# A change to a kernel

A Trainium2 kernel in raw Bass. Each change is traced through the code before it is run; then its result is given, and at the end why.

## The inputs

From the reference program:

~~~python
D_MODEL = 2048
BATCH = 1
SEQ = 256
DEPTH = 1
GRID_W = 64
D_ATTN = D_MODEL // 2
HEAD_DIM = 128
N_ATTN_HEADS = D_ATTN // HEAD_DIM
WIN_R = 8
WIN_C = 16
D_REC = D_MODEL - D_ATTN
REC_BLOCKS = 8
REC_BLOCK_W = D_REC // REC_BLOCKS
CONV_W = 4
C_RG = 8.0
D_IN_PROJ = 3 * D_ATTN + 2 * D_REC
D_FF = -(-8 * D_MODEL // (3 * 256)) * 256
D_PLE = 256
EPS = 1e-6
NEG_INF = -1e9
GLA_HEADS = 4
GLA_DK = 64
GLA_DV = 128
GLA_GATE_RANK = 16
GLA_TAU = 16.0
GLA_CHUNK = 64
DIL_HEADS = 12
DIL_PATTERNS = ((128, 1), (512, 4), (2048, 16))
ROPE_THETA = 500000.0
ROPE_DIM = HEAD_DIM // 4
MASK_VALUE = -1e30
PEER_HEADS = 8
PEER_NKEYS = 128
PEER_NEXPERTS = PEER_NKEYS * PEER_NKEYS
PEER_QDIM = 256
PEER_TOPK = 16
PEER_TOKEN_BLOCK = 128
GLA_QK_W = GLA_HEADS * GLA_DK
GLA_V_W = GLA_HEADS * GLA_DV
DIL_W = DIL_HEADS * HEAD_DIM
MIX_W = GLA_V_W + DIL_W
IN_SPLITS = (GLA_QK_W, GLA_QK_W, GLA_V_W, GLA_GATE_RANK, GLA_GATE_RANK, GLA_V_W, DIL_W, DIL_W, DIL_W)
IN_W = sum(IN_SPLITS)
def setup_inputs(seed=0):
    out = dict(first_inputs(seed))
    for name, value in second_inputs(seed + 1).items():
        if name != "x":
            out[name + "_2"] = value
    return out
def setup_inputs(seed=0):
    import zlib
    import numpy as np
    out = dict(_drawn_inputs(seed))
    spreads = {}
    factors = {'rpb': 4.123,
     'b_rg_a': 8.0,
     'b_rg_i': 8.0,
     'g_attn_out': 3.862,
     'g_rec_out': 3.746,
     'g_mix_post': 2.938,
     'g_ffn_pre': 3.043,
     'g_ffn_post': 3.99,
     'g_ple_pre': 7.586,
     'g_ple_post': 4.067,
     'norm1_g_2': 5.567,
     'gla_up_f_2': 3.262,
     'gla_bias_f_2': 6.991,
     'gla_up_b_2': 3.577,
     'gla_bias_b_2': 7.076,
     'gla_out_g_2': 25.692,
     'q_norm_g_2': 8.0,
     'k_norm_g_2': 8.0,
     'norm2_g_2': 33.68}
    for name, (base, spread) in spreads.items():
        noise = np.random.default_rng([zlib.crc32(name.encode()), seed]).standard_normal(out[name].shape)
        drawn = base * np.exp(spread * noise) if base else spread * noise
        out[name] = jnp.asarray(drawn.astype(out[name].dtype))
    for name, factor in factors.items():
        out[name] = (out[name] * factor).astype(out[name].dtype)
    return out
~~~

## The kernel

This version passes the check below. Parts that the changes do not touch are left out, as marked.

~~~python
import numpy as np
import concourse.bass as bass
from concourse import mybir
from contextlib import ExitStack
F32 = mybir.dt.float32
F32R = mybir.dt.float32r
U32 = mybir.dt.uint32
BF16 = mybir.dt.bfloat16
ALU = mybir.AluOpType
ACT = mybir.ActivationFunctionType
AX = mybir.AxisListType
P = 128
T = 256
TT = T // P
D = 2048
KB = D // P
# ... lines 17 to 26 left out
NKEY = 128
PIECE = 1024
STAGES = [("in1", 80), ("out1", 32), ("ffn", 176), ("down", 88), ("gate", 32), ("in2", 96),
          ("out2", 32), ("query", 32), ("peer_down", 256), ("peer_up", 256)]
# ... lines 31 to 36 left out
def after(name, pieces):
    return 4 * ROUND0[name] + pieces
# ... lines 39 to 51 left out
def shape_constants():
# ... lines 53 to 60 left out
    half = 16
    inv = np.float32(500000.0) ** (-np.arange(half, dtype=np.float32) / np.float32(half))
    ang = (np.arange(T, dtype=np.float32)[:, None] * inv[None, :]).astype(np.float32)
    put("cos", np.cos(ang).reshape(TT, P, half).transpose(1, 0, 2))
    put("sin", np.sin(ang).reshape(TT, P, half).transpose(1, 0, 2))
# ... lines 66 to 79 left out
def build(nc, stream, cols, cons, band, dil, x, rpb, w_gates, gains, p_t, w_proj, w_gd, up_fb,
          qk_gain, sub_keys, spill, out):
    ctx = ExitStack()
    with ctx:
# ... lines 84 to 104 left out
        W_AT = RING_AT + 40960
        assert base + W_AT + 131072 <= nc.sbuf_usable_end, (base, nc.sbuf_usable_end)
        xx = place("xx", [P, KB, 2, T], X_AT, F32R)
        xh, xl = xx[:, :, 0, :], xx[:, :, 1, :]
# ... lines 109 to 125 left out
        hi_done, unit_used, half_used = sem("hi_done"), sem("unit_used"), sem("half_used")
        lo_done = [sem(f"lo_done{k}") for k in range(4)]
        free_d, free_a = sem("free_d"), sem("free_a")
# ... lines 129 to 153 left out
        gate_summed, up_summed, down_summed = (sem(n) for n in (
            "gate_summed", "up_summed", "down_summed"))
# ... lines 156 to 236 left out
        wgd = place("wgd", [P, KB, 32], GZ + 28672)
        wgd_h = place("wgd_h", [P, KB, 32], GZ + 28672 + 2048, F32R)
        wgd_l = place("wgd_l", [P, KB, 32], GZ + 28672 + 4096, F32R)
# ... lines 240 to 251 left out
        qry_t = place("qry_t", [P, KB, T], W2_AT)
        keys_t = place("keys_t", [P, KB, NKEY], W2_AT + 16384)
# ... lines 254 to 270 left out
        gm = place("gm", [P, NKEY, T], W_AT)
        GATE0 = 48
# ... lines 273 to 276 left out
        def gated_before(j):
            return HOTS * min(max(j - GATE0, 0), GROUPS)
# ... lines 279 to 304 left out
        def t_bank(b):
            return ps[:, b, 0:T]
        def both_sums(b):
            return ps[:, b, :].rearrange("p (a t) -> p t a", a=2)
        def expert_sum(j):
            return ps[:, 6, (j % 2) * T:(j % 2) * T + T]
        def inc_at(d, c, half):
            nth = 1 if (d, c) in ((0, 2), (1, 1)) else 0
            return ps[:, 4 + c % 2 + 2 * nth, half * T:(half + 1) * T]
# ... lines 314 to 318 left out
        def _(sp):
# ... lines 320 to 324 left out
            with sp.Fori(1, ROUNDS) as i:
                for k in range(4):
                    sp.wait_ge(lo_done[k], i * 2)
                    sp.dma_start(raw[:, k, :], stream[bass.ds(i * 4 + k, 1)].rearrange(
# ... lines 329 to 336 left out
        def _(pool):
            def take_lo(i, k, first):
                pool.wait_ge(hi_done, i * 4 + (k + 1))
                for half, used in enumerate((half_used, unit_used)):
                    if not (first and k < 2):
                        pool.wait_ge(used, i * 4 + (k - 1))
                    n = slice(half * NCH, (half + 1) * NCH)
# ... lines 344 to 348 left out
            with pool.Fori(1, ROUNDS) as i:
# ... lines 350 to 352 left out
        def _(act):
# ... lines 354 to 357 left out
            def take_hi(i, k, first=False):
                if isinstance(i, int) and (i, k) in ahead:
                    return
                act.wait_ge(loaded[k], i * 16 + 16)
                if not first:
                    act.wait_ge(unit_used, i * 4 + (k - 3))
# ... lines 364 to 368 left out
            def x_split(n, gain, *kbs):
                for kb in kbs:
                    act.wait_ge(tr_done, 16 * n + kb + 1)
                    nc.scalar.activation(xh[:, kb, :], tr_slot(kb % 8), ACT.Copy,
                                         scale=col(gain, kb)).then_inc(x_hi, 1)
# ... lines 374 to 439 left out
            def gelu():
                act.wait_ge(yg_ready, 2)
                nc.scalar.activation(yg[:], yg[:], ACT.Gelu_apprx_tanh).then_inc(free_a, 8)
# ... lines 443 to 474 left out
            def mo_split(branch):
                act.wait_ge(mo_ready, 1 + branch)
                src, to, kb0 = ((xc, xrec[:, :, 0, :], 8), (attn_t, xh, 0))[branch]
# ... lines 478 to 522 left out
            def post_squares(name):
                ends = OUT1_ENDS if name == "out1" else [22 * (c + 1) for c in range(4)]
                a0 = {"out1": 8, "down": 56}[name]
                def squares(where):
                    pair = where % 2
                    act.wait_ge(unit_used, after(name, ends[where]))
                    if where >= 2:
                        act.wait_ge(free_a, a0 + where - 1)
                    for tt in range(TT):
                        ins = nc.scalar.activation(ps[:, 4 + 2 * pair + tt, :],
                                                   ps[:, 2 * pair + tt, :],
                                                   ACT.Square, accum_out=st(SSP + 4 * tt + where))
                    ins.then_inc(free_a, 1)
# ... lines 536 to 550 left out
            def silu(f, s):
                act.wait_ge(gate_summed, f + 1)
                act.wait_ge(prod_done, f - 1) if not isinstance(f, int) or f >= 2 else None
                nc.scalar.activation(sil[:, s, :], t_bank(4 + 2 * s), ACT.Silu).then_inc(free_a, 1)
            def ffn_pair(f0, r, first=False, last=False):
                for k in range(4):
                    take_hi(r, k)
                if not first:
# ... lines 559 to 565 left out
            ffn_pair(0, r0, first=True)
            ffn_pair(2, r0 + 2)
            with act.Fori(2, FB // 2 - 1) as i:
# ... lines 569 to 574 left out
            for c in range(4):
                with act.Fori(0, 5) as i:
# ... lines 577 to 595 left out
            def sigmoids(c):
                act.wait_ge(unit_used, after("gate", 8 * c + 8))
# ... lines 598 to 604 left out
                ins.then_inc(free_a, 1)
# ... lines 606 to 647 left out
            def silu_r():
                act.wait_ge(unit_used, after("in2", 24))
# ... lines 650 to 653 left out
                ins.then_inc(free_a, 1)
            def qk_squares(c):
                act.wait_ge(unit_used, after("in2", 32 + 8 * c))
# ... lines 657 to 663 left out
                ins.then_inc(free_a, 1)
# ... lines 665 to 689 left out
            for kb in range(4):
                act.wait_ge(g_pe, 8 + kb)
                nc.scalar.activation(xg[:, kb, 0, :], tr_slot(kb), ACT.Copy, scale=col("g_gla", kb))\
                    .then_inc(x_hi, 1)
            def att_hi(s):
                u = ATT0 + s
                if s < ATT_PIECES:
                    take_hi(ROUND0["in2"] + u // 4, u % 4)
            def head_hi(h):
                act.wait_ge(at_o, HEADS1 + h + 1)
                nc.scalar.activation(xq[:, h, 0, :], ps[:, 7, 0:T], ACT.Copy).then_inc(x_hi, 1)
            exps, copy_turned = attend(HEADS1, HEADS2, at2, dil_sb)
            att_hi(4)
            att_hi(5)
            att_hi(6)
            exps(0)
            for h in range(HEADS2):
                if h + 1 < HEADS2:
                    exps(h + 1)
                copy_turned(h)
                att_hi(7 + 2 * h)
                head_hi(h)
                att_hi(8 + 2 * h)
            att_hi(ATT_PIECES - 1)
            nc.scalar.activation(st(WARM), ones[:, 0:1], ACT.Sqrt)
            with act.Fori(4, 8) as i:
                for k in range(4):
                    take_hi(i + ROUND0["out2"], k)
            for c in range(3):
                x_squares(4, c)
            take_ahead(ROUND0["query"], 0, 1)
            x_squares(4, 3)
            x_root(4)
            norm(4, "g_n2", "query")
            act.dma_start(keys_t[:], sub_keys).then_inc(got_keys, 16)
            act.dma_start(spill, hx[:]).then_inc(spilled, 16)
            with act.Fori(2, 8) as i:
# ... lines 727 to 739 stand in the diff
                    to = gm[:, j, n:T] if isinstance(j, int) else \
                        gm[:, bass.ds(j, 1), :].rearrange("p a t -> p (a t)")
# ... lines 742 to 763 stand in the diff
            r0 = ROUND0["peer_up"]
            act.wait_ge(gated_done, GROUPS)
            def hidden_hi(i, k, half=0):
                j = i * 4 + (k - half * NKEY)
                h = gm[:, j, :] if isinstance(j, int) else \
                    gm[:, bass.ds(j, 1), :].rearrange("p a t -> p (a t)")
                nc.scalar.activation(hg_h[:, k, :], h, ACT.Copy).then_inc(hh_done, 1)
            take_ahead(r0, 0, 1)
            act.wait_ge(unit_used, after("peer_down", 255))
# ... lines 773 to 779 stand in the diff
            def up_round(i, half=0):
                for k in range(4):
                    act.wait_ge(unit_used, i * 4 + after("peer_up", k - 3))
                    hidden_hi(i, k, half)
                    take_hi(i + r0, k)
            act.wait_ge(act_gated, 127 - GATE0)
            with act.Fori(1, 32) as i:
                up_round(i)
            with act.Fori(32, 64) as i:
                up_round(i, half=1)
        @block.vector
        def _(dve):
            chain = Chain(dve, dch)
            link = chain.link
            V = nc.vector
            def x_rest(n, gain, *kbs):
                for kb in kbs:
                    dve.wait_ge(x_hi, 16 * BUILD[n] + kb + 1)
                    V.scalar_tensor_tensor(out=xl[:, kb, :], in0=tr_slot(kb % 8),
                                           scalar=col(gain, kb), in1=xh[:, kb, :].bitcast(F32),
                                           op0=ALU.mult, op1=ALU.subtract).then_inc(x_lo, 1)
            def x_scale(n, rows):
                dve.wait_ge(ss_done, 8 * n + 8)
                link(V.tensor_reduce(st(SS, 2), st(SSP, 8).rearrange("p (a b) -> p a b", a=2),
                                     AX.X, ALU.add))
                V.tensor_scalar(st(MS, 2), st(SS, 2), 1.0 / D, EPS, ALU.mult, ALU.add)\
                    .then_inc(ms_done, 1)
                dve.wait_ge(rms_done, n + 1)
                V.reciprocal(st(RX, 2), st(RT, 2)).then_inc(rx_done, 1)
                dve.wait_ge(rx_done, n + 1)
                if rows is None:
                    return
                for tt in range(TT):
# ... lines 813 to 825 left out
            x_rest(0, "g_mix", *range(KB))
            x_scale(0, 0)
            chain.inc(V.tensor_scalar(st(RXS, 2), st(RX, 2), SCALE, None, ALU.mult))
            def block_sum(b, to):
                dve.wait_ge(unit_used, after("in1", max(2 * b + 2, 8)))
                return V.tensor_reduce(to, both_sums(b % 4), AX.X, ALU.add)
            for n in range(8):
                block_sum(n, t_bank(4 + n % 4)).then_inc(free_d, 1)
                dve.wait_ge(free_d, n + 1)
                link(V.tensor_tensor(xr[:, n, 2:258], t_bank(4 + n % 4), rbc[:], ALU.mult))
# ... lines 836 to 888 left out
            def v_copy(c):
                dve.wait_ge(unit_used, after("in1", 40 + 8 * c))
# ... lines 891 to 926 left out
            dve.wait_ge(free_a, 8)
# ... lines 928 to 930 left out
            def attend(n0, heads, slots, bias_of, times):
                s_sb, p_sb_, pt = slots
                def first(h):
# ... lines 934 to 951 left out
                    V.tensor_reduce(st(NM + 2 * (h % 4), 2), s_sb[:, h % 2], AX.X, ALU.max,
# ... lines 953 to 971 left out
                return first, second
# ... lines 973 to 1003 left out
            first, second = attend(0, HEADS1, at1, lambda h: bias[:, h], None)
# ... lines 1005 to 1008 left out
            first(0)
# ... lines 1010 to 1014 left out
            first(1)
# ... lines 1016 to 1019 left out
            for h in range(2, HEADS1):
# ... lines 1021 to 1025 left out
                first(h)
# ... lines 1027 to 1039 left out
            def post_mean(squared=None):
                link(V.tensor_reduce(st(SS, 2), st(SSP, 8).rearrange("p (a b) -> p a b", a=2),
                                     AX.X, ALU.add))
# ... lines 1043 to 1046 left out
            def post_chunks(name, n):
                dve.wait_ge(got_gain, 16 * (n + 1))
                for c in range(4):
                    dve.wait_ge(free_a, {"out1": 8, "down": 56}[name] + c + 1)
# ... lines 1051 to 1060 left out
            def post(n, frees, gain, rows, scaled=False):
# ... lines 1062 to 1081 left out
                x_rest(n + 1, gain, *range(6, KB))
# ... lines 1083 to 1086 left out
            def hidden(f, s, first=False):
                dve.wait_ge(unit_used, after("ffn", 8) if first else f * 4 + after("ffn", 2))
                V.tensor_reduce(t_bank(4 + 2 * s), both_sums(2 * s), AX.X, ALU.add)\
                    .then_inc(gate_raw, 1)
                dve.wait_ge(gate_raw, f + 1)
                V.tensor_tensor(t_bank(4 + 2 * s), t_bank(4 + 2 * s), rbc[:], ALU.mult)\
                    .then_inc(gate_summed, 1)
                if not first:
                    dve.wait_ge(unit_used, f * 4 + after("ffn", 4))
                V.tensor_reduce(t_bank(5 + 2 * s), both_sums(2 * s + 1), AX.X, ALU.add)\
                    .then_inc(up_summed, 1)
                dve.wait_ge(free_a, f + 13)
                dve.wait_ge(up_summed, f + 1)
                V.tensor_tensor(prod[:, s, :], t_bank(5 + 2 * s), sil[:, s, :], ALU.mult)\
                    .then_inc(prod_done, 1)
                dve.wait_ge(prod_done, f + 1)
                V.tensor_copy(hid_h[:, bass.ds(f, 1), :].rearrange("p a t -> p (a t)")
                              if not isinstance(f, int) else hid_h[:, f, :], prod[:, s, :])\
                    .then_inc(hid_hi, 1)
                dve.wait_ge(hid_hi, f + 1)
                V.tensor_tensor(hid_l[:, bass.ds(f, 1), :].rearrange("p a t -> p (a t)")
                                if not isinstance(f, int) else hid_l[:, f, :], prod[:, s, :],
                                (hid_h[:, bass.ds(f, 1), :].rearrange("p a t -> p (a t)")
                                 if not isinstance(f, int) else hid_h[:, f, :]).bitcast(F32),
# ... lines 1111 to 1114 left out
            with dve.Fori(1, FB // 2) as i:
# ... lines 1116 to 1120 left out
            for c in range(4):
                dve.wait_ge(free_a, 60 + c + 1)
# ... lines 1123 to 1143 left out
            dve.wait_ge(unit_used, after("in2", 8))
            for b in range(4):
                V.tensor_reduce((qa_t, ka_t)[b // 2][:, b % 2, :], both_sums(b), AX.X, ALU.add)\
# ... lines 1147 to 1174 left out
            def n_copy(n, to):
                dve.wait_ge(unit_used, after("in2", 16 + 8 * n))
# ... lines 1177 to 1180 left out
            def qk_chunk(c):
                dve.wait_ge(free_a, 66 + c)
                n_copy(2 + c, lambda tt: qk_n[c // 3][:, tt, (c % 3) * NCH:(c % 3 + 1) * NCH])
            def qk_reduce(c):
                dve.wait_ge(free_a, 66 + c)
                for tt in range(TT):
                    ins = V.tensor_reduce(st(SSQ + 24 * (c // 3) + 12 * tt + 4 * (c % 3), 4),
                                          sqt[:, tt, :].rearrange("p (h e) -> p h e", e=HD),
                                          AX.X, ALU.add)
# ... lines 1190 to 1257 left out
            def states(d):
                dve.wait_ge(g_pe, 5 + d)
                for n in range(3):
                    c = n if d == 0 else 3 - n
                    for half in range(2):
                        at, m = inc_at(d, c, half), 2 * d + half
                        for hd in range(2):
                            rows = slice(64 * hd, 64 * hd + 64)
                            add = at[rows, hd * P:(hd + 1) * P]
                            new = state[rows, d, n, half, :]
                            if n == 0:
                                ins = V.tensor_copy(new, add)
                            else:
                                ins = V.scalar_tensor_tensor(
                                    out=new, in0=state[rows, d, n - 1, half, :],
                                    scalar=small[rows, GDEC + 4 * m + c:GDEC + 4 * m + c + 1],
                                    in1=add, op0=ALU.mult, op1=ALU.add)
                            if (n, half, hd) != (2, 1, 1):
# ... lines 1276 to 1295 left out
            link(V.tensor_reduce(st(GSS, 8), g3[:].rearrange("p a (b e) -> p (a b) e", e=HD),
                                 AX.X, ALU.add))
# ... lines 1298 to 1309 left out
            for kb in range(4):
                dve.wait_ge(x_hi, 80 + kb + 1)
                V.scalar_tensor_tensor(out=xg[:, kb, 1, :], in0=tr_slot(kb), scalar=col("g_gla", kb),
                                       in1=xg[:, kb, 0, :].bitcast(F32), op0=ALU.mult,
# ... lines 1314 to 1323 left out
            first, second = attend(HEADS1, HEADS2, at2, lambda h: dil_sb[:, 0], dil_sb[:, 1])
            first(0)
            for h in range(HEADS2):
                second(h)
                if h:
                    head_out2(h - 1)
                if h + 1 < HEADS2:
                    first(h + 1)
                if h == 2:
                    n_copy(9, lambda tt: vn[:, tt, NCH:2 * NCH])
                if h == 6:
                    n_copy(10, lambda tt: vn[:, tt, 2 * NCH:3 * NCH])
            head_out2(HEADS2 - 1)
            for c in range(4):
                dve.wait_ge(unit_used, after("out2", (15, 16, 24, 32)[c]))
                for tt in range(TT):
                    v = hx[:, tt, c * NCH:(c + 1) * NCH]
                    ins = V.tensor_tensor(v, ps[:, 2 * ((c + 1) % 2) + tt, :], v, ALU.add)
                    if tt == 0:
                        chain.inc(ins)
                ins.then_inc(h_new, 1)
            x_scale(4, None)
            def xn_chunk(c):
                f = slice(c * NCH, (c + 1) * NCH)
                for tt in range(TT):
                    ins = V.tensor_scalar(xn[:, tt, f], hx[:, tt, f], st(RX + tt), None, ALU.mult)
                    if tt == 0:
                        chain.inc(ins)
                ins.then_inc(xn_done, 1)
            xn_chunk(0)
            xn_chunk(1)
            x_rest(4, "g_n2", 0, 1, 2, 3)
            xn_chunk(2)
            x_rest(4, "g_n2", 4, 5)
            xn_chunk(3)
            x_rest(4, "g_n2", *range(6, KB))
            for b in range(KB):
# ... lines 1361 to 1366 stand in the diff
                dve.wait_ge(key_scores, tt + 1)
                for r in lists:
                    chain.inc(V.max(top[:, r, 0:8], lists[r]))
                chain.wait()
                for r in lists:
# ... lines 1372 to 1384 stand in the diff
            cand_v = cand[:].rearrange("p n (a b) -> p n a b", b=16)
            link(V.tensor_tensor(cand_v, pairs_ps[:, :, 0, :].unsqueeze(3).to_broadcast([P, 16, 16, 16]),
# ... lines 1387 to 1405 stand in the diff
            chain.wait()
            chain.inc(V.tensor_scalar(pos_a[:], pos[:], 4, None, ALU.logical_shift_right))
            link(V.tensor_scalar(pos_b[:], pos[:], 15, None, ALU.bitwise_and))
# ... lines 1409 to 1428 stand in the diff
            V.tensor_copy(j_t[:], ps[:, 5, 0:T])
            V.tensor_copy(gate_t[:, :, 0], ps[:, 6, 0:T]).then_inc(gate_split, 1)
            for part in range(2):
                dve.wait_ge(gate_split, 2 * part + 1)
                V.tensor_tensor(gate_rest[:], gate_rest[:] if part else ps[:, 6, 0:T],
                                gate_t[:, :, part], ALU.subtract).then_inc(gate_split, 1)
# ... lines 1435 to 1441 stand in the diff
                chain.inc(V.tensor_tensor(
                    hot_i[:], iota_ps.unsqueeze(1).to_broadcast([P, HOTS, P]),
                    i_t[:, tokens_of(m)].unsqueeze(2).to_broadcast([P, HOTS, P]), ALU.is_equal))
                for n in range(HOTS):
                    t = HOTS * m + n
                    ins = V.scalar_tensor_tensor(
                        out=hot_j[:, n], in0=iota_ps.unsqueeze(1).to_broadcast([P, 3, P]),
                        scalar=j_t[:, t:t + 1],
                        in1=gate_t[:, t, :].unsqueeze(2).to_broadcast([P, 3, P]),
                        op0=ALU.is_equal, op1=ALU.mult)
                ins.then_inc(hot_done, 1)
            def gate_block(j):
                n = gated_before(j)
                dve.wait_ge(free_a, 72 + j)
                dve.wait_ge(gated_done, n // HOTS)
                V.tensor_tensor(gm[:, j, 0:n], expert_sum(j)[:, 0:n], gm[:, j, 0:n], ALU.mult)\
                    .then_inc(act_gated, 1)
            def block_sums(j):
                dve.wait_ge(unit_used, after("peer_down", 2 * j + 2))
                if j >= GATE0 + 2:
                    dve.wait_ge(free_a, 70 + j)
                    dve.wait_ge(act_gated, max(j - 2 - GATE0, 0))
                V.tensor_reduce(expert_sum(j), both_sums(j % 4), AX.X, ALU.add)\
                    .then_inc(down_summed, 1)
            def gate_tokens(m):
                dve.wait_ge(gmat_done, m + 1)
                j = GATE0 + m + 1
                dve.wait_ge(free_a, 71 + j)
                gates = ps[:, 4 + m % 2, :].rearrange("p (t j) -> p t j", j=P)
                v = gm[:, 0:j, tokens_of(m)].rearrange("p j t -> p t j")
                chain.inc(V.tensor_tensor(v, gates[:, :, 0:j], v, ALU.mult))
                v = gm[:, j:NKEY, tokens_of(m)].rearrange("p j t -> p t j")
                V.tensor_copy(v, gates[:, :, j:NKEY]).then_inc(gated_done, 1)
            def hidden_lo(p, k):
                dve.wait_ge(hh_done, p + (k + 1))
                h = gm[:, k, :] if isinstance(p, int) else \
                    gm[:, bass.ds(p + k, 1), :].rearrange("p a t -> p (a t)")
# ... lines 1479 to 1481 left out
            for m in range(GROUPS):
                block_sums(GATE0 + m)
                if m + 1 < GROUPS:
                    one_hots(m + 1)
                if m:
                    gate_block(GATE0 + m)
                gate_tokens(m)
            for j in range(GATE0 + GROUPS, NKEY):
# ... lines 1490 to 1497 left out
            with dve.Fori(1, 32) as i:
                for k in range(4):
                    hidden_lo(i * 4, k)
            def hidden_lo_again(i, k):
                dve.wait_ge(hh_done, i * 4 + (k + 1))
                V.tensor_tensor(hg_l[:, k, :], gm[:, bass.ds(i * 4 + (k - NKEY), 1), :].rearrange(
                    "p a t -> p (a t)"), hg_h[:, k, :].bitcast(F32), ALU.subtract)\
                    .then_inc(hl_done, 1)
            def add_residual(b):
                tt, c = out_part(b)
                v = hx_end[:, tt, c * NCH:(c + 1) * NCH]
                V.tensor_tensor(v, ps[:, b, :], v, ALU.add).then_inc(fin_done, 1)
            with dve.Fori(32, 34) as i:
                for k in range(4):
                    hidden_lo_again(i, k)
            dve.wait_ge(got_h, 16)
            dve.wait_ge(unit_used, after("peer_up", 128))
            for b in range(4):
                add_residual(b)
            with dve.Fori(34, 64) as i:
                for k in range(4):
                    hidden_lo_again(i, k)
            dve.wait_ge(unit_used, PIECES)
            for b in range(4, 8):
                add_residual(b)
        @block.tensor
        def _(pe):
            M = nc.tensor
            def exact(out_ap, a, b, n, start, stop):
                M.matmul(out_ap, a[0], b[0], start=start, stop=False)
                M.matmul(out_ap, a[0], b[1], start=False, stop=False)
                return M.matmul(out_ap, a[1], b[0], start=False, stop=stop)
            def ready(i, k, half):
                pe.wait_ge(lo_done[k], i * 2 + (half + 1))
            def pair(i_, b_, w_h, w_l, first, last):
# ... lines 1533 to 1539 stand in the diff
                        if j % 4 == 0:
# ... lines 1541 to 1551 stand in the diff
                            ins.then_inc(unit_used, 1)
            def turn_for(n, q):
                turn(n, range(4) if q == 0 else range(2 * q + 2, min(2 * q + 4, KB)))
                pe.wait_ge(x_lo, 16 * BUILD[n] + 2 * q + 2)
            def first_blocks(i, n, rows):
                for q in range(8):
                    turn_for(n, q)
                    for j in range(2):
                        if (q, j) == (7, 1) and rows is not None:
                            pe.wait_ge(dg_done, rows + 1)
                            for tt in range(TT):
                                ins = plain(ps[:, 4, tt * P:(tt + 1) * P], ones, dg[:, tt, :], True,
                                            True)
                            ins.then_inc(rr_done, 1)
                        ready(i + q // 4, q % 4, j)
                        for b in range(4):
                            f = slice(j * NCH + b * P, j * NCH + (b + 1) * P)
                            ins = pair(2 * q + j, b, hi[:, q % 4, f], lo[:, q % 2, f],
                                       (q, j) == (0, 0), (q, j) == (7, 1))
                        ins.then_inc((half_used, unit_used)[j], 1)
            def n_piece(i, k, pair, kb0, first, last, a=None):
                ah, al = a or (xh, xl)
                for j in range(2):
                    ready(i, k, j)
                    for tt in range(TT):
                        act_ = [m[:, kb0 + j, tt * P:(tt + 1) * P] for m in (ah, al)]
                        w = [m[:, s, j * NCH:(j + 1) * NCH] for m, s in ((hi, k), (lo, k % 2))]
                        ins = exact(ps[:, 2 * pair + tt, :], act_, w, NCH, first and j == 0,
                                    last and j == 1)
                    ins.then_inc((half_used, unit_used)[j], 1)
            def n_chunk(i, pair, norm=None, between=None, at=4):
                for q in range(8):
                    if norm is not None:
# ... lines 1585 to 1587 left out
                    n_piece(i + q // 4, q % 4, pair, 2 * q, q == 0, q == 7)
            def turn(n, kbs):
                for kb in kbs:
                    if kb % 4 == 0:
                        pe.wait_ge(*((got_x[kb // 4], 16) if n == 0 else
                                     (h_new, 4 * (n - 1) + kb // 4 + 1) if n < 4 else
                                     (xn_done, kb // 4 + 1)))
                    src = hx if n < 4 else xn
                    if kb >= 4:
                        pe.wait_ge(x_lo, 16 * BUILD[n] + kb - 3)
                    for tt in range(TT):
                        ins = M.transpose(tr_slot(kb % 8)[:, tt * P:(tt + 1) * P],
                                          src[:, tt, kb * P:(kb + 1) * P], ident)
# ... lines 1601 to 1616 left out
            for b in range(4, 16):
# ... lines 1618 to 1621 left out
                t_block(b // 2, 2 * (b % 2), b % 4)
# ... lines 1623 to 1666 left out
            for m in range(16):
                pe.wait_ge(free_d, 9 + m // 2 if m < 4 else 10 + m - 3)
                t_block(12 + m // 2, 2 * (m % 2), m % 4)
# ... lines 1670 to 1718 left out
            for c in range(2, 4):
                pe.wait_ge(free_d, 26 + c - 1)
                pe.wait_ge(free_a, 8 + c - 1)
                for q in range(8):
                    out1_piece(8 * c + q, q, c)
            pe.wait_ge(free_a, 12)
            r0 = ROUND0["ffn"]
            def ffn_blocks(i):
                for s in range(2):
                    pe.wait_ge(gate_raw, i * 2 + (s - 1))
                    t_block(i * 2 + (r0 + s), 0, 2 * s)
                    pe.wait_ge(up_summed, i * 2 + (s - 1))
                    t_block(i * 2 + (r0 + s), 2, 2 * s + 1)
            pe.wait_ge(free_d, 30)
            first_blocks(r0, 1, 1)
            with pe.Fori(1, FB // 2) as i:
# ... lines 1735 to 1747 left out
            for c in range(2):
                pe.wait_ge(free_d, 75 + c)
                pe.wait_ge(free_a, 57 + c)
# ... lines 1751 to 1758 left out
            for c in range(4):
                if c == 0:
                    pe.wait_ge(free_d, 78)
                    pe.wait_ge(free_a, 60)
                elif c >= 2:
                    pe.wait_ge(free_a, 60 + c - 1)
# ... lines 1765 to 1769 left out
                if c == 0:
                    pe.wait_ge(x_lo, 16 * BUILD[2] + KB)
                    embedding(0)
            r0 = ROUND0["in2"]
            pe.wait_ge(free_a, 64)
# ... lines 1775 to 1777 left out
            for kb in range(KB):
                ins = exact(ps[0:32, 4, 0:T], [m[:, kb, :] for m in (wgd_h, wgd_l)],
                            [m[:, kb, :] for m in (xh, xl)], T, kb == 0, kb == KB - 1)
# ... lines 1781 to 1804 left out
            def increments(d):
                pe.wait_ge(g_dve, 6 + d)
                for n in range(3):
                    c = n if d == 0 else 3 - n
                    rows = slice(64 * (c % 2), 64 * (c % 2) + 64)
                    for half in range(2):
                        ins = plain(inc_at(d, c, half), kst[rows, c // 2, 2 * d + half, :],
                                    va[rows, c // 2, half * T:(half + 1) * T], True, True)
                ins.then_inc(g_pe, 1)
            def gla_out():
                pe.wait_ge(g_dve, 8)
                for tt in range(TT):
                    for h in range(4):
                        bank, at_ = 4 + 2 * tt + h % 2, (h // 2) * P
                        rows = slice(64 * (h % 2), 64 * (h % 2) + 64)
                        for d in range(2):
                            o = (2 * d + h // 2) * P
                            plain(ps[:, bank, at_:at_ + P], sc_t[:, 2 * tt + h % 2, o:o + P],
                                  va[:, tt, h * P:(h + 1) * P], d == 0, False,
                                  skip_group_check=True)
                        for c in (2 * tt, 2 * tt + 1):
                            for d in range(2):
# ... lines 1827 to 1829 left out
                                half = slice(64 * (c % 2), 64 * (c % 2) + 64)
                                ins = plain(ps[half, bank, at_:at_ + P],
# ... lines 1832 to 1852 left out
            for n in range(9):
                for s_, v_ in zip((free_d, free_a), waits[n]):
# ... lines 1855 to 1864 left out
            for kb in range(4):
                for tt in range(TT):
                    ins = M.transpose(tr_slot(kb)[:, tt * P:(tt + 1) * P],
                                      o_n[:, tt, kb * P:(kb + 1) * P], ident)
# ... lines 1869 to 1876 left out
            def att_piece(s):
                u = ATT0 + s
                i, k = ROUND0["in2"] + u // 4, u % 4
                if s < 16:
                    if s == 0:
                        pe.wait_ge(free_d, 89)
                        pe.wait_ge(free_a, 71)
# ... lines 1884 to 1900 left out
            att_piece(3)
            pe.wait_ge(k_copied, HEADS2)
            scores, turned, heads_out = attend(
                HEADS1, HEADS2, at2, lambda h: q_t2[:, h, :], lambda h: k_t2[:, h, :],
                lambda h, kt: vn[:, kt, h * P:(h + 1) * P], lambda h: pe.wait_ge(x_lo, 84 + h))
            scores(0)
            scores(1)
            att_piece(4)
            for h in range(HEADS2):
                turned(h)
                att_piece(5 + 2 * h)
                if h + 2 < HEADS2:
                    scores(h + 2)
                heads_out(h)
                att_piece(6 + 2 * h)
            for s in range(5 + 2 * HEADS2, ATT_PIECES):
                att_piece(s)
            r0 = ROUND0["out2"]
            for c in range(2, 4):
                pe.wait_ge(h_new, 12 + c - 1)
                for q in range(8):
                    out2_piece(r0 + 2 * c + q // 4, q % 4, c, q)
            pe.wait_ge(h_new, 16)
            first_blocks(ROUND0["query"], 4, None)
            for b in range(4, KB):
                pe.wait_ge(free_d, 92 + b - 3)
                t_block(ROUND0["query"] + b // 2, 2 * (b % 2), b % 4)
            def scores_of_keys(tt):
                for r in range(16):
                    ins = plain(ps[:, 4 + r // 4, (r % 4) * P:(r % 4 + 1) * P],
                                qry_t[:, r, tt * P:(tt + 1) * P], keys_t[:, r, :], True, True)
                ins.then_inc(key_scores, 1)
            pe.wait_ge(free_d, 108)
# ... lines 1934 to 1955 stand in the diff
                for tt in range(TT):
# ... lines 1957 to 1963 stand in the diff
                pe.wait_ge(hot_done, m + 1)
                if not isinstance(m, int) or m >= 2:
                    pe.wait_ge(gated_done, m - 1)
                for n in range(HOTS):
                    for part in range(3):
                        ins = plain(ps[:, 4 + j % 2, n * P:(n + 1) * P], hot_i[:, n, :],
                                    hot_j[:, n, part, :], part == 0, part == 2)
# ... lines 1971 to 1987 stand in the diff
                                    [m[:, q, n * NCH:(n + 1) * NCH]
                                     for m, q in ((hi, k), (lo, k % 2))], NCH, first, last)
                        if tt == 1:
                            ins.then_inc((half_used, unit_used)[n], 1)
            r0 = ROUND0["peer_up"]
            for k in range(4):
                up_piece(0, k, 0, first=k == 0)
            with pe.Fori(1, 31) as i:
                for k in range(4):
                    up_piece(i, k, 0)
            for k in range(4):
                up_piece(31, k, 0, last=k == 3)
            for k in range(4):
                up_piece(32, k, 1, first=k == 0)
            with pe.Fori(33, 63) as i:
                for k in range(4):
                    up_piece(i, k, 1)
            for k in range(4):
                up_piece(63, k, 1, last=k == 3)
def pieces_t(w, blocks):
    w = w.reshape(2, 8, P, -1, P)[:, :, :, blocks]
    return w.transpose(3, 0, 2, 1, 4).reshape(-1, P, PIECE)
def pieces_first(w, blocks):
    w = w.reshape(8, 2, P, -1, P)[:, :, :, blocks]
    return w.transpose(0, 2, 1, 3, 4).reshape(-1, P, PIECE)
def pieces_n(w, first, chunks):
    w = w[:, first:first + chunks * NCH].reshape(-1, 2, P, chunks, NCH)
    return w.transpose(3, 0, 2, 1, 4).reshape(-1, P, PIECE)
def pieces_two(w):
    w = w[:, 0:2 * NCH].reshape(-1, 2, P, 2, NCH)
    return w.transpose(0, 3, 2, 1, 4).reshape(-1, P, PIECE)
def pieces_in_turn(w, order):
    w = w.reshape(-1, 2, P, 4, NCH).transpose(0, 3, 2, 1, 4)
    return np.stack([w[q, c] for q, c in order]).reshape(-1, P, PIECE)
def lay_out(x, p, g_mix_pre, w_in, rpb, conv_w, conv_b, w_rg_a, b_rg_a, w_rg_i, b_rg_i, lam,
# ... lines 2023 to 2034 left out
    stream = np.concatenate([
# ... lines 2036 to 2047 left out
        pieces_t(peer_w_query_2[0], np.arange(4, KB)), down.reshape(-1, P, PIECE),
# ... lines 2049 to 2056 left out
    wide = rpb[0][:, (row[None, :] - row[:, None] + 7)[:, :, None, None],
                  np.clip(gap, 0, 30)[None, None]]
    wide = np.where((gap >= 0) & (gap <= 30), wide, np.zeros((), rpb.dtype))
    wide = wide.transpose(1, 3, 0, 2, 4).reshape(TT, P, HEADS1, T).transpose(1, 2, 0, 3)
# ... lines 2061 to 2064 left out
    return {
# ... lines 2066 to 2071 left out
        "rpb": wide,
# ... lines 2073 to 2077 left out
        "w_gd": win2[:, 1024:1056].reshape(KB, P, 32).transpose(1, 0, 2),
        "up_fb": up_fb,
        "qk_gain": np.broadcast_to(np.stack([q_norm_g_2[0], k_norm_g_2[0]]), (P, 2, HD)),
        "sub_keys": peer_sub_keys_2[0].transpose(3, 0, 1, 2).reshape(P, KB, NKEY),
# ... lines 2082 to 2098 left out
~~~

## The check

Each version is built for the chip and then run in the instruction-level simulator with its race detector on. The run must end, and the outputs must be finite and agree with the reference within bounds. A version can fail by a data race, a semaphore race, a deadlock, NaN or inf, wrong values, a read of memory that it has not written, or a refusal by the build. The simulator fills memory that was never written with NaN and refuses most reads of bytes that still belong to an earlier tile.

## Change 1, to the kernel above

~~~diff
--- before.py
+++ after.py
@@ -727,13 +727,15 @@
                 for k in range(4):
                     take_hi(i + ROUND0["query"], k)
             act.wait_ge(spilled, 16)
-            def expert_gelu(j, bank):
+            def expert_gelu(j):
                 if isinstance(j, int) and j >= GATE0:
-                    act.wait_ge(down_summed, j - GATE0 + 1)
+                    act.wait_ge(down_summed, j + 1)
                     n, v = gated_before(j), expert_sum(j)
                 else:
-                    act.wait_ge(unit_used, j * 2 + after("peer_down", 2))
-                    n, v = 0, t_bank(bank)
+                    act.wait_ge(down_summed, j + 1)
+                    n = 0
+                    v = gm[:, j, :] if isinstance(j, int) else \
+                        gm[:, bass.ds(j, 1), :].rearrange("p a t -> p (a t)")
                 if n:
                     ins = nc.scalar.activation(v[:, 0:n], v[:, 0:n], ACT.Gelu_apprx_tanh)
                 if n < T:
@@ -742,22 +744,24 @@
                     ins = nc.scalar.activation(to, v[:, n:T], ACT.Gelu_apprx_tanh)
                 ins.then_inc(free_a, 1)
             r0 = ROUND0["peer_down"]
-            def gelu_rounds(j0, r, first=False):
+            def gelu_rounds(j0, r, behind=1, first=False):
                 for half in range(2):
                     for k in range(2):
                         take_hi(r + half, k)
-                    if not (first and half == 0):
-                        expert_gelu(j0 + (2 * half - 1), (2 * half - 1) % 4)
+                    if not (first and 2 * half < behind):
+                        expert_gelu(j0 + (2 * half - behind))
                     for k in range(2, 4):
                         take_hi(r + half, k)
-                    expert_gelu(j0 + 2 * half, 2 * half)
-            gelu_rounds(0, r0, True)
+                    if not (first and 2 * half + 1 < behind):
+                        expert_gelu(j0 + (2 * half + 1 - behind))
+            gelu_rounds(0, r0, 2, True)
             with act.Fori(1, 7) as i:
-                gelu_rounds(i * 4, i * 2 + r0)
+                gelu_rounds(i * 4, i * 2 + r0, 2)
             act.wait_ge(route_m, 1)
             nc.scalar.activation(route[:, 2, :], route[:, 2, :], ACT.Exp).then_inc(route_e, 1)
             with act.Fori(7, GATE0 // 4) as i:
-                gelu_rounds(i * 4, i * 2 + r0)
+                gelu_rounds(i * 4, i * 2 + r0, 2)
+            expert_gelu(GATE0 - 2)
             act.wait_ge(routed, 1)
             for i in range(GATE0 // 4, 32):
                 gelu_rounds(i * 4, i * 2 + r0)
@@ -773,7 +777,7 @@
             for k in range(4):
                 hidden_hi(0, k)
             take_ahead(r0, 2)
-            expert_gelu(127, 3)
+            expert_gelu(127)
             take_ahead(r0, 3)
             act.wait_ge(unit_used, after("peer_up", 0))
             act.dma_start(hx_end[:], spill).then_inc(got_h, 16)
@@ -1361,6 +1365,11 @@
                 dve.wait_ge(unit_used, after("query", max(2 * b + 2, 8)))
                 V.tensor_reduce(qry_t[:, b, :], both_sums(b % 4), AX.X, ALU.add)\
                     .then_inc(free_d, 1)
+            def early_sums(*js):
+                for j in js:
+                    dve.wait_ge(unit_used, after("peer_down", 2 * j + 2))
+                    V.tensor_reduce(gm[:, j, :], both_sums(j % 4), AX.X, ALU.add)\
+                        .then_inc(down_summed, 1)
             for tt in range(TT):
                 lists = {16 * tt + r: ps[:, 4 + r // 4, (r % 4) * P:(r % 4 + 1) * P]
                          for r in range(16)}
@@ -1372,13 +1381,19 @@
                     chain.inc(V.max_index(top_u[:, r, 0:8], top[:, r, 0:8], lists[r]))
                     V.match_replace(sc_rest[:, r, :], top[:, r, 0:8], lists[r], -3e38)\
                         .then_inc(lists_read, 1)
+                    if r % 16 == 15:
+                        early_sums(12 * tt)
                 dve.wait_ge(lists_read, 16 * (tt + 1))
                 for r in lists:
                     chain.inc(V.max(top[:, r, 8:16], sc_rest[:, r, :]))
                 chain.wait()
+                early_sums(12 * tt + 1)
                 for r in lists:
                     chain.inc(V.max_index(top_u[:, r, 8:16], top[:, r, 8:16], sc_rest[:, r, :]))
+                if tt == 0:
+                    early_sums(*range(2, 12))
             chain.wait()
+            early_sums(14)
             link(V.tensor_copy(top_ps, top[:]))
             pairs = top[:].rearrange("p (n c) k -> p n c k", c=2)
             pairs_ps = top_ps.rearrange("p (n c) k -> p n c k", c=2)
@@ -1387,19 +1402,25 @@
                                  pairs[:, :, 1, :].unsqueeze(2).to_broadcast([P, 16, 16, 16]),
                                  ALU.add))
             link(V.tensor_copy(top_i, top_u[:]))
+            early_sums(15)
             for r in range(16):
                 chain.inc(V.max(best[:, r, 0:8], cand[:, r, :]))
             chain.wait()
+            early_sums(16)
             for r in range(16):
                 chain.inc(V.max_index(pos[:, r, 0:8], best[:, r, 0:8], cand[:, r, :]))
                 chain.inc(V.match_replace(cand_rest[:, r, :], best[:, r, 0:8], cand[:, r, :],
                                           -3e38))
+                if r % 8 == 7:
+                    early_sums(17 + r // 8)
             chain.wait()
             for r in range(16):
                 chain.inc(V.max(best[:, r, 8:16], cand_rest[:, r, :]))
             chain.wait()
+            early_sums(19)
             for r in range(16):
                 chain.inc(V.max_index(pos[:, r, 8:16], best[:, r, 8:16], cand_rest[:, r, :]))
+            early_sums(20)
             V.tensor_tensor(route[:, 2, :].rearrange("p (n k) -> p n k", k=16), best[:],
                             best[:, :, 0:1].to_broadcast([P, 16, 16]), ALU.subtract)\
                 .then_inc(route_m, 1)
@@ -1409,20 +1430,25 @@
             chain.inc(V.tensor_copy(pos_f[:, 0, :], pos_a[:].rearrange("p a b -> p (a b)")))
             link(V.tensor_copy(pos_f[:, 1, :], pos_b[:].rearrange("p a b -> p (a b)")))
             keys_i = top_i.rearrange("p (n c) k -> p n c k", c=2)
+            early_sums(21)
             for c in range(2):
                 link(V.tensor_tensor(pick[:], pos_f[:, c, :].unsqueeze(2).to_broadcast([P, 256, 16]),
                                      iota[:, 0:16].unsqueeze(1).to_broadcast([P, 256, 16]),
                                      ALU.is_equal))
+                early_sums(22 + 3 * c)
                 pv = pick[:].rearrange("p (n k) a -> p n k a", k=16)
                 link(V.tensor_tensor(pv, pv, keys_i[:, :, c, :].unsqueeze(2).to_broadcast(
                     [P, 16, 16, 16]), ALU.mult))
+                early_sums(23 + 3 * c)
                 link(V.tensor_reduce(route[:, c, :], pick[:], AX.X, ALU.add))
+                early_sums(24 + 3 * c)
             dve.wait_ge(route_e, 1)
             gates_v = route[:, 2, :].rearrange("p (n k) -> p n k", k=16)
             link(V.tensor_reduce(st(RSUM, 16), gates_v, AX.X, ALU.add))
             link(V.reciprocal(st(RSUM, 16), st(RSUM, 16)))
             V.tensor_tensor(gates_v, gates_v, st(RSUM, 16).unsqueeze(2).to_broadcast([P, 16, 16]),
                             ALU.mult).then_inc(route_ready, 1)
+            early_sums(*range(28, 40))
             dve.wait_ge(route_turned, 1)
             link(V.tensor_copy(iota_ps, iota))
             V.tensor_copy(i_t[:], ps[:, 4, 0:T])
@@ -1435,7 +1461,9 @@
                 dve.wait_ge(gate_split, 2 * part + 2)
                 V.tensor_copy(gate_t[:, :, part + 1], gate_rest[:])\
                     .then_inc(gate_split if part == 0 else routed, 1)
+                early_sums(40 + part)
             dve.wait_ge(routed, 1)
+            early_sums(*range(42, GATE0))
             def one_hots(m):
                 if m:
                     dve.wait_ge(gmat_done, m)
@@ -1533,7 +1561,7 @@
                 M.matmul(ps[:, b_, :], w_h, xx[:, i_].rearrange("p a t -> p (a t)"), start=first,
                          stop=False)
                 return M.matmul(t_bank(b_), w_l, xh[:, i_, :], start=False, stop=last)
-            def t_block(i, k0, bank, wide=True):
+            def t_block(i, k0, bank):
                 for half in range(2):
                     k = k0 + half
                     for j in range(8):
@@ -1541,11 +1569,7 @@
                             ready(i, k, j // 4)
                         kb = 8 * half + j
                         w = [m[:, s, j * P:(j + 1) * P] for m, s in ((hi, k), (lo, k % 2))]
-                        if wide:
-                            ins = pair(kb, bank, *w, kb == 0, kb == KB - 1)
-                        else:
-                            ins = exact(t_bank(bank), w, (xh[:, kb, :], xl[:, kb, :]), T,
-                                        kb == 0, kb == KB - 1)
+                        ins = pair(kb, bank, *w, kb == 0, kb == KB - 1)
                         if j == 3:
                             ins.then_inc(half_used, 1)
                         if j == 7:
@@ -1934,22 +1958,19 @@
             pe.wait_ge(got_keys, 16)
             scores_of_keys(0)
             r0 = ROUND0["peer_down"]
-            def down_blocks(i, after_block=None, wide=False, summed=False):
+            def down_blocks(i, after_block=None):
                 for j in range(4):
-                    if summed:
-                        pe.wait_ge(down_summed, i * 4 + (j - 3 - GATE0))
-                    else:
-                        pe.wait_ge(free_a, i * 4 + (71 + j - 3))
-                    t_block(i * 2 + (r0 + j // 2), 2 * (j % 2), j, wide=wide)
+                    pe.wait_ge(down_summed, i * 4 + (j - 3))
+                    t_block(i * 2 + (r0 + j // 2), 2 * (j % 2), j)
                     if after_block:
                         after_block(i, j)
             for j in range(4):
-                t_block(r0 + j // 2, 2 * (j % 2), j, wide=False)
+                t_block(r0 + j // 2, 2 * (j % 2), j)
             with pe.Fori(1, 3) as i:
                 down_blocks(i)
             pe.wait_ge(lists_read, 16)
             scores_of_keys(1)
-            with pe.Fori(3, 8) as i:
+            with pe.Fori(3, 10) as i:
                 down_blocks(i)
             pe.wait_ge(route_ready, 1)
             for k in range(3):
@@ -1957,7 +1978,7 @@
                     ins = M.transpose(ps[:, 4 + k, tt * P:(tt + 1) * P],
                                       route[:, k, tt * P:(tt + 1) * P], ident)
             ins.then_inc(route_turned, 1)
-            with pe.Fori(8, GATE0 // 4) as i:
+            with pe.Fori(10, GATE0 // 4) as i:
                 down_blocks(i)
             def gates_of(i, j):
                 m = i * 4 + (j - GATE0)
@@ -1971,17 +1992,17 @@
                 ins.then_inc(gmat_done, 1)
             pe.wait_ge(routed, 1)
             g0 = GATE0 // 4
-            down_blocks(g0, gates_of, True)
+            down_blocks(g0, gates_of)
             with pe.Fori(g0 + 1, g0 + GROUPS // 4) as i:
-                down_blocks(i, gates_of, True, True)
+                down_blocks(i, gates_of)
             with pe.Fori(g0 + GROUPS // 4, 32) as i:
-                down_blocks(i, None, True, True)
+                down_blocks(i)
             def up_piece(i, k, half, first=False, last=False):
                 pe.wait_ge(hl_done, i * 4 + (k + 1))
                 for n in range(2):
                     ready(i + r0, k, n)
                     if first and half == 0:
-                        pe.wait_ge(down_summed, 127 - GATE0 + n)
+                        pe.wait_ge(down_summed, 127 + n)
                     for tt in range(TT):
                         ins = exact(ps[:, 4 * half + 2 * tt + n, :],
                                     [m[:, k, tt * P:(tt + 1) * P] for m in (hg_h, hg_l)],
~~~

### Trace

1. Hunks in order.
- `expert_gelu`: drops the `bank` argument. For j < 48 it waits `down_summed >= j+1` and reads `gm[:, j, :]` in place, no longer PSUM `t_bank`. For j >= 48 the count is rebased to j+1.
- `gelu_rounds`: gains `behind`, 2 up to block 47; an extra `expert_gelu(GATE0 - 2)` is added.
- `expert_gelu(127)`: signature only.
- DVE: `early_sums` reduces banks 0-3 into `gm[:, j, :]` and increments `down_summed`; calls are spread through the routing code.
- PE `t_block`: always `pair`, 512 columns of a bank.
- PE `down_blocks`: waits `down_summed` instead of `free_a`; the split around `route_ready` moves from round 8 to round 10.
- `up_piece`: waits `127 + n`.

2. Is each j summed exactly once, in order? tt=0 gives 0 (at r=15), 1, then 2..11. tt=1 gives 12 (at r=31) and 13. Then 14, 15, 16; r=7 gives 17 and r=15 gives 18; then 19, 20, 21. c=0 gives 22, 23, 24 and c=1 gives 25, 26, 27. Then 28..39, part 0 and 1 give 40 and 41, and 42..47 follow. `block_sums(48)` continues. So sum j brings `down_summed` to j+1, and every rebased constant can be read that way.

3. Gelu coverage. `gelu_rounds(0, r0, 2, True)` skips `0 < 2` and `1 < 2`, then runs gelu 0 and 1. Round i=1 (j0=4) runs 2, 3, 4, 5. i=6 (j0=24) runs 22..25. i=11 (j0=44) runs 42..45. Then 46 explicitly, and `gelu_rounds(48)` with behind=1 starts at 47 and runs to 50. The last round (j0=124) ends at 126, and 127 follows. Each block occurs once in order, so `free_a` still reaches 72+j after gelu j, as `block_sums` (`70 + j` for gelu j-2) and `gate_tokens` need.

4. Bank reuse on PE. Block b waits `i * 4 + (j - 3)` = b-3, meaning sum b-4 is complete, the last reader of bank b%4. Block 4 waits 1, block 39 waits 36, block 48 waits 45, block 127 waits 124. Blocks 0-3 carry no wait; the earlier `free_d` 108 wait covers the query sums, whose sixteen increments by `block_sum`-like reduces end there. For `up_piece`, n=0 writes banks 0 and 2, last read by sums 124 and 126; 127 covers them. n=1 writes banks 1 and 3 and waits 128, covering 125 and 127.

5. Is the removed ACT wait a loss? ACT no longer reads banks 0-3 before block 48, so DVE's `down_summed` is the complete release. The upper half of banks 0-3 is newly written. Could `top_ps` or `iota_ps` sit there? Their definition is left out. PE formerly wrote banks 0-3 all through routing, unordered with those reads, and the PSUM page makes the collision unit bank × quadrant, so residence there would already have collided. Blocks 48 on also wrote those banks in full while `iota_ps` was live.

6. Does `early_sums` write `gm` before the spill of `hx` ends? The ACT line `act.wait_ge(spilled, 16)` guarded the old `gm` writer, and DVE has no such wait. If `hx` lies under `gm`, the order has to come another way. The wait stands before `gelu_rounds(0, ...)`, whose `take_hi(r, 0)` is the first printed hi conversion of peer_down. Pool's `take_lo` waits `hi_done`, PE's `ready` waits `lo_done`, block 0 then increments `unit_used`, and sum 0 waits `after("peer_down", 2)`. ACT cannot issue that conversion before the spill count is met, so sum 0 is behind the DMA by this chain.

7. Deadlock, first section. Sum 0 needs only block 0, whose hi pieces are taken with no gelu before them. `lists_read` 16 needs nothing from the PE beyond scores 0. PE runs blocks 0-11 and then waits `lists_read` 16; block 11 needs `down_summed` 8. ACT order is: hi for 8, gelu 6, hi for 9, gelu 7, hi for 10, gelu 8, hi for 11, gelu 9. Hi for block 11 needs sum 8, which DVE makes in `range(2, 12)` before waiting `key_scores` 2. Sums 9, 10 and 11 then proceed, and scores 1 follows block 11. There is no cycle.

8. Middle section. ACT waits `route_m` after gelu 25, with hi taken through block 27. DVE signals `route_m` after sum 20, which needs hi 20, available after gelu 17. DVE waits `route_e` after sum 27; block 27 has its hi before gelu 25, and gelu 25 needs sum 25, which precedes that wait. Block 27 on PE needs sum 23. With behind=1, sum 27 would have hi 27 only after gelu 25 as well, so the deeper lag is not harmful. `Exp` then releases `route_e`.

9. End section. DVE signals `route_ready` before sums 28..39. PE runs to block 39 (`Fori(3, 10)`), needing `down_summed` 36; hi 39 needs gelu 36, which needs sum 36. PE then transposes, and DVE takes `route_turned`. Sums 40 and 41 need blocks 40 and 41, issued after the transposes. `routed` rises before sum 41 through its own copy. ACT's gelu 46 waits `down_summed` 47, made after DVE's `routed` wait; ACT has hi 47 already taken before gelu 45. Block 47 needs sum 43. PE then waits `routed`, already met. The section closes.

10. Are routing scratch buffers under `gm` rows now written earlier? The `place` lines are left out. Rows through 26 were formerly written by ACT before `route_m`, and now by sums no earlier than their own block. Rows 27-31 formerly followed `route_m`, and sums 27-31 still do. Rows 32-39 formerly followed the route transposes on PE; they are now written after the `route_ready` instruction but before PE reads `route`. Only a `route` tile inside rows 32-39 would break, and no printed line puts it there. Rows 46 and 47 are summed after `routed`.

11. Operand rules. The reduce reads PSUM and writes fp32 SBUF, with a `[P, T, 2]` input and `[P, T]` output, the same form as `qry_t[:, b, :]`. ACT reads and writes `gm[:, j, :]` at identical addresses, streaming in place; the dynamic form yields `[P, T]`, and `v[:, n:T]` with n=0 is whole. ACT's read is ordered by `down_summed`, and `gate_tokens` by `free_a`. `pair` on stage data `xx` uses `xh` and `xl` filled by `norm(4)` and `x_rest(4)`. It forms the same three products as `exact`, and `both_sums` adds the halves; the value is unchanged but for rounding. New DVE inputs start at partition 0, so the quadrant hang of the Trainium skill's VectorE page has no case here.

12. Neighbours on DVE. `early_sums` uses no chain count, so `chain.wait` and `link` values are undisturbed, and inserted sums touch only banks 0-3 and `gm`. PE scores into banks 4-7 are unaffected.

13. Weighing. Counts, order and bank releases agree, and no wait cycle appears. The riskiest new access is the DVE write of `gm[:, 0, :]` without its own `spilled` wait, closed by `act.wait_ge(spilled, 16)` standing ahead of the first peer_down `take_hi`. The unseen placement of `route` leaves a small doubt. The version is expected to pass.

Verdict before the run: it passes the check (chance of passing: 88 in 100).

### Result

The version passed the check. It also gave the right result on a Trainium2 chip.

## Why change 1 passed

A near version deadlocked:

~~~text
DeadlockException: Deadlock detected!
simulate(): machine quiescent with 52 timeline(s) still parked — deadlock:
  core 0 I-14088: parked on SemWait { wait: SyncWait { sync_type: semaphore, id: 109, ant_name: Some("lo_done2"), wait_mode: sem_ge_reg, wait_value: None, wait_reg: Some("PE_tmp_14046") }, receive_overhead_ns: 29 }
  c
~~~

From that version to this one:

~~~diff
--- before.py
+++ after.py
@@ -756,9 +756,9 @@
                         expert_gelu(j0 + (2 * half + 1 - behind))
             gelu_rounds(0, r0, 2, True)
-            with act.Fori(1, 9) as i:
+            with act.Fori(1, 7) as i:
                 gelu_rounds(i * 4, i * 2 + r0, 2)
             act.wait_ge(route_m, 1)
             nc.scalar.activation(route[:, 2, :], route[:, 2, :], ACT.Exp).then_inc(route_e, 1)
-            with act.Fori(9, GATE0 // 4) as i:
+            with act.Fori(7, GATE0 // 4) as i:
                 gelu_rounds(i * 4, i * 2 + r0, 2)
             expert_gelu(GATE0 - 2)
~~~

The easiest break was the `route_m`/`route_e` handshake between ACT and DVE, and the loop bound in `with act.Fori(1, 7) as i:` keeps it right. The rule comes from the code: before its `Exp`, ACT may wait only for sums that DVE makes before `dve.wait_ge(route_e, 1)`. Those are sums 0 to 27 (the last is `early_sums(24 + 3 * c)` at c=1). With bound 7 the last gelu before `Exp` is 25, which waits `down_summed` 26. Sum 28 comes from `early_sums(*range(28, 40))`, after the `route_e` wait.

The near version's `Fori(1, 9)` puts rounds i=7 and i=8 before `Exp`. In round i=7 (j0=28), ACT takes hi pieces for blocks 28, 29 and 30, then reaches gelu 28, which waits `down_summed` 29. DVE waits for `route_e`, which ACT would raise only later, so there is a cycle.

The message fits. PE can run block 30, but block 31 starts at piece k=2, and its `lo_done2` needs Pool, which needs the `hi_done` that ACT never gives. The printed part names only PE's wait; the parked ACT and DVE waits follow from the printed code.

The trace in hindsight. The forecast was right. Step 8 decided it: gelu 25 needs sum 25, and that precedes DVE's `route_e` wait.

In step 8's clause "With behind=1, sum 27 would have hi 27 only after gelu 25 as well" the last two words are false. With behind=2, round j0=24 takes hi 27 after gelu 24 and before gelu 25. Only behind=1 would put it after gelu 25. The step's own earlier words, "block 27 has its hi before gelu 25", are right.

Step 13 named the spill order as the riskiest access; the near run shows the `route_e` cycle was a real risk.

Steps 5 and 10 rested on left-out placements of `top_ps`, `iota_ps` and `route`; the passing run, with its chip run, settles both doubts for this version. Step 10's "before PE reads `route`" does not hold for row 39: sum 39 waits for block 39, after which PE goes straight on to the transposes, so nothing orders the two.

To carry over. When a loop's producer moves to another engine that itself waits on this engine mid-way, compare the last index the loop consumes before its signal (25 here) with the last index produced before the other engine's wait (27 here).
